# A change to a kernel

A Trainium2 kernel in Tile for eight cores. Each change is traced through the code before it is run; then its result is given, and at the end why.

## The inputs

From the reference program:

~~~python
D_MODEL = 2048
BATCH = 1
SEQ = 256
DEPTH = 1
CHUNK = 64
Q_BLOCK = 128
D_MIX = D_MODEL
A_HEADS = 8
A_DK = 64
A_DV = 2 * A_DK
A_WIDTH = A_HEADS * A_DV
B_HEADS = 4
B_WIDTH = D_MIX - A_WIDTH
B_DV = B_WIDTH // B_HEADS
B_DK = B_DV // 2
GATE_RANK = 16
GATE_TAU = 16.0
N_BUCKETS = 32
MAX_DISTANCE = 256
N_GROUPS = 4
EXPERTS_PER_GROUP = 8
N_EXPERTS = N_GROUPS * EXPERTS_PER_GROUP
TOP_K = 2
D_EXPERT = D_MODEL // 4
MOE_BLOCK = 128
EPS = 1e-6
NEG_INF = -1e30
SZ_QA = A_HEADS * 2 * A_DK
SZ_KA = A_HEADS * 2 * A_DK
SZ_VA = A_WIDTH
SZ_QB = B_HEADS * B_DK
SZ_KB = B_HEADS * B_DK
SZ_VB = B_WIDTH
SZ_RB = B_WIDTH
SZ_ZB = GATE_RANK
D_IN = SZ_QA + SZ_KA + SZ_VA + SZ_QB + SZ_KB + SZ_VB + SZ_RB + SZ_ZB
kernel_name = "hybrid_diffattn_gla_hmoe_block"
_drawn_inputs = setup_float32
def setup_float32(seed: int = 0) -> dict:
    key = jax.random.key(0)
    ks = jax.random.split(key, 26)
    f32 = jnp.float32
    nrm = lambda k, shape, s: jax.random.normal(k, shape, f32) * s
    gain = lambda k, shape: 1.0 + 0.05 * jax.random.normal(k, shape, f32)
    D, L = D_MODEL, DEPTH
    return {
        "x": nrm(ks[0], (BATCH, SEQ, D), 1.0),
        "c": nrm(ks[1], (BATCH, D), 1.0),
        "rel_bias": nrm(ks[2], (N_BUCKETS, A_HEADS), 0.5),
        "w_ada": nrm(ks[3], (L, D, 6 * D), 0.5 * D ** -0.5),
        "b_ada": nrm(ks[4], (L, 6 * D), 0.02),
        "g_pre_mix": gain(ks[5], (L, D)),
        "g_post_mix": gain(ks[6], (L, D)),
        "w_in": nrm(ks[7], (L, D, D_IN), D ** -0.5),
        "w_alpha": nrm(ks[8], (L, GATE_RANK, B_HEADS * B_DK), GATE_RANK ** -0.5),
        "b_alpha": nrm(ks[9], (L, B_HEADS * B_DK), 0.1),
        "lam_q1": nrm(ks[10], (L, A_DK), 0.1),
        "lam_k1": nrm(ks[11], (L, A_DK), 0.1),
        "lam_q2": nrm(ks[12], (L, A_DK), 0.1),
        "lam_k2": nrm(ks[13], (L, A_DK), 0.1),
        "g_sub_a": gain(ks[14], (L, A_DV)),
        "g_norm_b": gain(ks[15], (L, B_DV)),
        "w_out": nrm(ks[16], (L, D_MIX, D), D_MIX ** -0.5),
        "g_pre_ffn": gain(ks[17], (L, D)),
        "g_post_ffn": gain(ks[18], (L, D)),
        "w_router_g": nrm(ks[19], (L, D, N_GROUPS), D ** -0.5),
        "b_router_g": nrm(ks[20], (L, N_GROUPS), 0.01),
        "w_router_e": nrm(ks[21], (L, D, N_EXPERTS), D ** -0.5),
        "b_router_e": nrm(ks[22], (L, N_EXPERTS), 0.01),
        "w1": nrm(ks[23], (L, N_EXPERTS, D, D_EXPERT), D ** -0.5),
        "w3": nrm(ks[24], (L, N_EXPERTS, D, D_EXPERT), D ** -0.5),
        "w2": nrm(ks[25], (L, N_EXPERTS, D_EXPERT, D), D_EXPERT ** -0.5),
    }
def setup_float32(seed=0):
    import zlib
    import numpy as np
    out = dict(_drawn_inputs(seed))
    spreads = {}
    factors = {'lam_q1': 4.51, 'g_post_ffn': 3.868, 'b_router_g': 8.0, 'b_router_e': 3.975}
    for name, (base, spread) in spreads.items():
        noise = np.random.default_rng([zlib.crc32(name.encode()), seed]).standard_normal(out[name].shape)
        drawn = base * np.exp(spread * noise) if base else spread * noise
        out[name] = __import__('jax').numpy.asarray(drawn.astype(out[name].dtype))
    for name, factor in factors.items():
        out[name] = (out[name] * factor).astype(out[name].dtype)
    return out
def setup_inputs():
    return {k: jnp.asarray(v).astype(jnp.bfloat16) for k, v in setup_float32(0).items()}
~~~

## The kernel

This version passes the check below.

~~~python
import numpy as np
from concourse import mybir
import concourse.bass as bass
A = mybir.AluOpType
AF = mybir.ActivationFunctionType
AX = mybir.AxisListType
BF = mybir.dt.bfloat16
F16 = mybir.dt.float16
F32 = mybir.dt.float32
NP_BF = mybir.dt.np(mybir.dt.bfloat16) if hasattr(mybir.dt, "np") else None
G8 = [list(range(8))]
CAP = 64
NBIG = 8
PAD = 73
EPS = 1e-6
def input_shard_spec():
    all8 = ("core_a", "core_b", "hbm")
    quad = ("core_b", "hbm")
    return {
        "w1": (None, all8, None, None),
        "w3": (None, all8, None, None),
        "w2": (None, all8, None, None),
        "w_out": (None, all8, None),
        "rel_bias": (None, quad),
        "w_alpha": (None, None, quad),
        "b_alpha": (None, quad),
    }
def _bucket(rel):
    nb, mx = 16, 8
    n = np.abs(rel)
    nf = np.maximum(n, 1).astype(np.float32)
    large = mx + (np.log(nf / np.float32(mx)) / np.float32(np.log(256 / mx)) * np.float32(nb - mx)).astype(np.int32)
    large = np.minimum(large, nb - 1)
    return np.where(rel > 0, nb, 0) + np.where(n < mx, n, large)
def _constants():
    p = np.arange(128)
    eye = np.eye(128, dtype=np.float32)
    upper = (p[:, None] < p[None, :]).astype(np.float32)
    ones = np.ones((128, 128), np.float32)
    same = (p[:, None] // 64) == (p[None, :] // 64)
    rev = ((p[:, None] > p[None, :]) & same).astype(np.float32) / 16.0
    ind = np.stack([(p // 64 == n).astype(np.float32) / 16.0 for n in range(2)], 1)
    c16 = np.concatenate([eye, upper, ones, rev, ind, eye[::-1]], 1).astype(np.float16)
    blk = (p[:, None] // 4 == p[None, :] // 4).astype(np.float32)
    iota = np.broadcast_to(np.arange(CAP, dtype=np.float32), (128, CAP))
    c32 = np.concatenate([blk, iota], 1).astype(np.float16)
    u = np.arange(384) - 256
    oh = np.zeros((32, 384), np.float32)
    oh[_bucket(u), np.arange(384)] = -1.0
    flag = np.zeros((8, 128, 2), np.float32)
    flag[:4, :, 0] = 1.0
    flag[4:, :, 1] = 1.0
    return c16, c32, oh.astype(np.float16), flag
def kernel(tc, ins, outs):
    nc = tc.nc
    PE, V, S, Q, GP = nc.tensor, nc.vector, nc.scalar, nc.sync, nc.gpsimd
    c16n, c32n, ohn, flagn = _constants()
    c16d = nc.inline_tensor(c16n, name="c16d")
    c32d = nc.inline_tensor(c32n, name="c32d")
    ohd = nc.inline_tensor(ohn, name="ohd")
    flagd = nc.inline_tensor(flagn, name="flagd")
    biasd = nc.dram_tensor("bias_skew", [2 * 384], BF)
    S.preload_act_table_set("natural_log_exp_and_others")
    from contextlib import ExitStack
    with ExitStack() as es:
        pool = es.enter_context(tc.sbuf_pool(name="keep", bufs=1))
        big = es.enter_context(tc.sbuf_pool(name="big", bufs=NBIG))
        pp = es.enter_context(tc.psum_pool(name="pp", bufs=8))
        xhp = es.enter_context(tc.sbuf_pool(name="xhp", bufs=1))
        cur = [pool]
        early = ExitStack()
        late = ExitStack()
        epool = early.enter_context(tc.sbuf_pool(name="early", bufs=1))
        def K(name, shape, dt):
            return pool.tile(shape, dt, name=name)
        def T(name, shape, dt, tag=None, bufs=None):
            return cur[0].tile(shape, dt, name=name, tag=tag or name, bufs=bufs)
        cur[0] = epool
        def B(name, shape, dt=BF):
            return big.tile(shape, dt, name=name, tag="big")
        def P(name, shape, dt=F32):
            return pp.tile(shape, dt, name=name, tag="ps")
        xh = xhp.tile([128, 2, 4096], F16, name="xh", tag="xh")
        xs = xh[:, 1].bitcast(BF).rearrange("p (c f) -> p c f", c=2)
        c16 = K("c16", [128, 642], F16)
        rowc = T("rowc", [16, 128], BF)
        rv = lambda nm: ins[nm][0].rearrange("(r f) -> r f", f=128)
        Q.dma_start(out=rowc[:], in_=rv("c"))
        Q.dma_start(out=c16[:], in_=c16d[:])
        Q.dma_start(out=xs, in_=ins["x"][0].rearrange("(c p) f -> p c f", p=128))
        rows = T("rows", [67, 128], BF)
        rowb = T("rowb", [12, 128], BF)
        relb = T("relb", [32, 2], BF)
        GP.dma_start(out=relb[:], in_=ins["rel_bias"][:, :])
        oh = T("oh", [32, 384], F16)
        GP.dma_start(out=oh[:], in_=ohd[:])
        for i, nm in enumerate(("g_pre_mix", "g_post_mix", "g_pre_ffn", "g_post_ffn")):
            GP.dma_start(out=rows[16 * i : 16 * i + 16, :], in_=rv(nm))
        GP.dma_start(out=rows[64:65, :], in_=ins["g_sub_a"][:, :])
        GP.dma_start(out=rows[65:67, :], in_=rv("g_norm_b"))
        pid = nc.sync.partition_id()
        gpid = nc.gpsimd.partition_id()
        hist = []
        def dep(i, on):
            tc.add_manual_dep(
                i.ins, on.ins.name,
                mybir.DependencyInfo(mybir.DependencyClass.Sync, mybir.DependencyReason.DATA),
                reason="throttle",
            )
        def wdma(out, in_, small=False):
            i = Q.dma_start(out=out, in_=in_)
            back = 4 if small else 2
            if len(hist) >= back:
                dep(i, hist[-back])
            hist.append(i)
            return i
        Q.dma_start(
            out=rowb[:],
            in_=ins["b_ada"][0].rearrange("(j f) -> j f", j=6)[:, bass.ds(pid * 256, 256)].rearrange("j (b f) -> j b f", f=128),
        )
        wada = ins["w_ada"][0].rearrange("(k p) (j f) -> p k j f", p=128, j=6)
        wa1 = B("wa1", [128, 2, 16, 256])
        for j in range(2):
            Q.dma_start(out=wa1[:, j], in_=wada[:, :, j, bass.ds(pid * 256, 256)])
        c32 = K("c32", [128, 256 + CAP], F32)
        flag = K("flag", [128, 2], F32)
        GP.dma_start(out=flag[:], in_=flagd[bass.ds(gpid, 1)].rearrange("a p f -> (a p) f"))
        isb = Q.snap(pid // 4)
        r4 = nc.s_assert_within(Q.snap(pid - isb * 4), 0, 3)
        stp = nc.s_assert_within(Q.snap((256 - isb * 128) * r4), 0, 768)
        off0 = nc.s_assert_within(Q.snap(stp + isb * 3072), 0, 3456)
        off1 = nc.s_assert_within(Q.snap(stp + 128 + isb * 3456), 128, 3968)
        off2 = nc.s_assert_within(Q.snap(1024 + r4 * 256 + isb * 3072), 1024, 4864)
        off3 = nc.s_assert_within(Q.snap(2048 + r4 * 256 + isb * 3072), 2048, 5888)
        ident = c16[:, 0:128]
        upper = c16[:, 128:256]
        ones16 = c16[:, 256:384]
        revm = c16[:, 384:512]
        indm = c16[:, 512:514]
        flip = c16[:, 514:642]
        ident32 = c32[:, 0:128]
        blk4 = c32[:, 128:256]
        iota = c32[:, 256 : 256 + CAP]
        w_in = ins["w_in"][0].rearrange("(k p) f -> p k f", p=128)
        wibt = B("wib", [128, 8192])
        wib = wibt[:, 0 : 16 * 272].rearrange("p (k f) -> p k f", k=16)
        Q.dma_start(out=wib[:, :, 256:272], in_=w_in[:, :, 6144:6160])
        Q.dma_start(out=wib[:, :, 0:256], in_=w_in[:, :, bass.ds(off3, 256)])
        idb = K("idb", [128, 128], BF)
        V.tensor_copy(idb[:], ident)
        psc = P("psc", [128, 16], BF)
        PE.transpose(psc[:, :], rowc[:, :], idb[0:16, 0:16])
        cT = T("cT", [128, 16], F32)
        V.tensor_copy(cT[:], psc[:])
        cT = cT[:]
        sg = T("sg", [128, 16], F32)
        V.tensor_scalar_max(sg[:], cT, -80.0)
        S.activation(sg[:], sg[:], AF.Exp, scale=-1.0)
        V.tensor_scalar_add(sg[:], sg[:], 1.0)
        V.reciprocal(sg[:], sg[:])
        sc = T("sc", [128, 16], F16)
        V.tensor_mul(sc[:], sg[:], cT)
        psb_ = P("psb_", [128, 12], BF)
        PE.transpose(psb_[:, :], rowb[:, :], idb[0:12, 0:12])
        bada = K("bada", [128, 12], F32)
        V.tensor_copy(bada[:], psb_[:])
        bada1, bada2 = bada[:, 0:4], bada[:, 4:12]
        bvs = T("bvs", [2, 384], BF)
        bt0 = T("bt0", [128, 2, 128], BF)
        bt1 = T("bt1", [128, 2, 256], BF)
        GP.memset(bt0[64:128, :, 64:128], 1e30)
        GP.memset(bt1[64:128, :, 192:256], 1e30)
        st = T("st", [128, 2], F32)
        xn = xh[:, 0].rearrange("p (c f) -> p c f", c=2)
        S.activation(xn[:, 0, :], xs[:, 0, :], AF.Square, accum_out=st[:, 0:1])
        V.scalar_tensor_tensor(
            out=xn[:, 1, :], in0=xs[:, 1, :], scalar=1.0, in1=xs[:, 1, :], op0=A.mult, op1=A.mult, accum_out=st[:, 1:2]
        )
        def rstd(out, ss, n, name):
            V.tensor_scalar(out=out, in0=ss, scalar1=1.0 / n, scalar2=EPS, op0=A.mult, op1=A.add)
            S.activation(out, out, AF.Ln)
            S.activation(out, out, AF.Exp, scale=-0.5)
        rx = T("rx", [128, 2], F32)
        rstd(rx[:], st[:], 2048, "rx")
        for c in range(2):
            V.tensor_scalar(out=xn[:, c, :], in0=xs[:, c, :], scalar1=rx[:, c : c + 1], scalar2=None, op0=A.mult)
        pb = P("pb", [2, 384])
        PE.matmul(pb[:], lhsT=relb[:], rhs=oh[:], start=True, stop=True)
        S.copy(bvs[:], pb[:])
        S.dma_start(out=biasd[:].rearrange("(h f) -> h f", h=2), in_=bvs[:])
        pa = P("pa", [128, 4])
        for j in range(2):
            for b in range(2):
                for k in range(16):
                    PE.matmul(
                        pa[:, 2 * j + b : 2 * j + b + 1], lhsT=wa1[:, j, k, b * 128 : (b + 1) * 128],
                        rhs=sc[:, k : k + 1], start=k == 0, stop=k == 15,
                    )
        a1 = T("a1", [128, 4], F32)
        a1i = V.tensor_add(a1[:], pa[:], bada1)
        a1g = T("a1g", [128, 8, 4], F32)
        def exchange(stream, pairs, **kw):
            with tc.collective(
                replica_groups=G8, shared_outs=[sy for _, _, sy in pairs], sems=len(pairs), stream=stream
            ) as cc:
                incs = []
                for (o, i, sy), sem in zip(pairs, cc.sems):
                    incs.append(cc.remote_dma_broadcast_einops(o, i, remote_sem=sem, **kw))
                for (o, i, sy), sem, inc in zip(pairs, cc.sems, incs):
                    cc.wait_inc(sem, inc, acquire=[sy])
        exchange("s0", [(a1g[:], a1[:], a1g[:])], repeat="R p f -> S p R f")
        tick = T("tick", [1, 1], F32)
        ti = GP.tensor_copy(tick[:], a1[0:1, 0:1])
        wsrc = T("wsrc", [128, 512], F16)
        V.tensor_scalar(out=wsrc[:], in0=xn[:, 0, 0:512], scalar1=a1[:, 0:1], scalar2=None, op0=A.mult)
        psv = P("psv", [128, 67], BF)
        pvi = PE.transpose(psv[:, :], rows[:, :], idb[0:67, 0:67])
        dep(pvi, a1i)
        vec = K("vec", [128, 67], F32)
        V.tensor_copy(vec[:], psv[:])
        gpreT, gpmT, gpfT, gqfT = (vec[:, 16 * i : 16 * i + 16] for i in range(4))
        warm = P("warm", [128, 512])
        for i in range(6):
            PE.matmul(warm[:], lhsT=ident, rhs=wsrc[:], start=True, stop=True)
        amul = T("amul", [128, 8, 2], F32)
        ami = V.scalar_tensor_tensor(
            out=amul[:], in0=a1g[:, :, 2:4], scalar=1.0, in1=gpreT.rearrange("p (r b) -> p r b", b=2), op0=A.add, op1=A.mult
        )
        for b, bt, nk in ((0, bt0, 128), (1, bt1, 256)):
            for q in range(2):
                nq = nk - 64 * q
                o = 256 - 128 * b - 127 + 64 * q
                src = bass.AP(biasd[:].tensor, o, [[1, 64], [384, 2], [1, nq]])
                dep(GP.dma_start(out=bt[64 * q : 64 * q + 64, :, 0:nq], in_=src), ami)
        wia = B("wia", [128, 16, 512])
        i = wdma(wia[:, :, 256:512], w_in[:, :, bass.ds(off2, 256)])
        dep(i, ti)
        wdma(wia[:, :, 0:128], w_in[:, :, bass.ds(off0, 128)])
        wdma(wia[:, :, 128:256], w_in[:, :, bass.ds(off1, 128)])
        c32h = T("c32h", [128, 128 + CAP], F16)
        dep(GP.dma_start(out=c32h[:], in_=c32d[:]), ami)
        dep(GP.tensor_copy(c32[:, 0:128], ident), ami)
        GP.tensor_copy(c32[:, 128:], c32h[:])
        wa2 = [B(f"wa2{i}", [128, 2, 16, 256]) for i in range(2)]
        for j in range(4):
            wdma(wa2[j // 2][:, j % 2], wada[:, :, 2 + j, bass.ds(pid * 256, 256)])
        wout = xh[:, 0].bitcast(BF).rearrange("p (c f) -> p c f", c=2)
        lamr = T("lamr", [128, 4, 64], BF)
        for i, nm in enumerate(("lam_q1", "lam_k1", "lam_q2", "lam_k2")):
            dep(GP.dma_start(out=lamr[:, i, :], in_=ins[nm][0:1, :].broadcast_to([128, 64])), ami)
        wal = T("wal", [17, 128], BF)
        dep(GP.dma_start(out=wal[0:16, :], in_=ins["w_alpha"][0]), ami)
        dep(GP.dma_start(out=wal[16:17, :], in_=ins["b_alpha"][:, :]), ami)
        w13 = []
        w2c = []
        def load_w13(e):
            r = []
            for nm in ("w1", "w3"):
                t = B(f"{nm}_{e}", [128, 16, 512])
                src = ins[nm][0, e].rearrange("(k p) f -> p k f", p=128)
                for h in range(8):
                    wdma(t[:, 2 * h : 2 * h + 2, :], src[:, 2 * h : 2 * h + 2, :], True)
                r.append(t)
            w13.append(r)
        def load_w2(n):
            t = B(f"w2_{n}", [128, 4, 4, 512])
            for e in range(4):
                src = ins["w2"][0, e].rearrange("(f p) d -> p f d", p=128)
                for h in range(2):
                    wdma(t[:, e, 2 * h : 2 * h + 2], src[:, 2 * h : 2 * h + 2, n * 512 : (n + 1) * 512], True)
            w2c.append(t)
        hT = xh[:, 1].rearrange("p (k t) -> p k t", k=16)
        for k4 in range(4):
            pt = P("pt", [128, 4, 256], F16)
            for i in range(4):
                k = 4 * k4 + i
                for c in range(2):
                    PE.transpose(pt[:, i, c * 128 : (c + 1) * 128], xn[:, c, k * 128 : (k + 1) * 128], ident)
            for i in range(4):
                k = 4 * k4 + i
                am, sh = amul[:, k // 2, k % 2 : k % 2 + 1], a1g[:, k // 2, k % 2 : k % 2 + 1]
                if k % 8 not in (1, 4, 6):
                    hti = V.tensor_scalar(out=hT[:, k, :], in0=pt[:, i, :], scalar1=am, scalar2=sh, op0=A.mult, op1=A.add)
                else:
                    S.activation(hT[:, k, :], pt[:, i, :], AF.Identity, scale=am, bias=sh)
        wdma(wout, ins["w_out"][0].rearrange("(c p) f -> p c f", p=128))
        for e in range(4):
            load_w13(e)
        qkT = T("qkT", [128, 4, 256], F16)
        kvb = T("kvb", [128, 2, 384], F16)
        vA = T("vA", [128, 2, 256], F16)
        z16 = T("z16", [128, 2, 16], F16)
        zT = T("zT", [32, 256], F16)
        GP.memset(zT[:], 1.0)
        sr = T("sr", [128, 2, 256], F32)
        for c in range(2):
            ps = P("psb", [128, 272])
            for k in range(16):
                PE.matmul(ps[:], lhsT=hT[:, k, c * 128 : (c + 1) * 128], rhs=wib[:, k, :], start=k == 0, stop=k == 15)
            V.tensor_copy(z16[:, c, :], ps[:, 256:272])
            V.tensor_copy(vA[:, c, :], ps[:, 0:256])
        pzt = P("pzt", [16, 2, 128], F16)
        lastpe = [None]
        def proj(b):
            ps = P("ps", [128, 256])
            for k in range(16):
                lastpe[0] = PE.matmul(ps[:], lhsT=wia[:, k, b * 128 : (b + 1) * 128], rhs=hT[:, k, :], start=k == 0, stop=k == 15)
            if b < 2:
                V.tensor_scalar(out=qkT[:, b, :], in0=ps[:], scalar1=qs[:, 0:1], scalar2=None, op0=A.mult)
            else:
                S.copy(qkT[:, b, :], ps[:])
        qs = T("qs", [128, 1], F32)
        dep(V.tensor_scalar(out=qs[:], in0=flag[:, 0:1], scalar1=-0.125, scalar2=flag[:, 1:2], op0=A.mult, op1=A.add), hti)
        proj(2)
        for c in range(2):
            PE.transpose(pzt[:, c, :], z16[:, c, :], ident)
        zi = V.tensor_copy(zT[0:16, :], pzt[:].rearrange("p c f -> p (c f)"))
        pal = P("pal", [128, 2, 128])
        for c in range(2):
            PE.matmul(pal[:, c, :], lhsT=zT[0:17, c * 128 : (c + 1) * 128], rhs=wal[:], start=True, stop=True)
        proj(3)
        xo = K("xo", [128, 4, 128], BF)
        xsrc = ins["x"][0].rearrange("(c s j) (n t f) -> c t s j n f", c=2, s=8, n=4, t=4)
        for c in range(2):
            for t in range(4):
                i = GP.dma_start(
                    out=xo[4 * c + t :: 8, :, :],
                    in_=xsrc[c, t, bass.ds(gpid, 1)].rearrange("a j n f -> (a j) n f"),
                )
                dep(i, zi)
        na = T("na", [128, 2, 128], F32)
        S.activation(na[:], pal[:], AF.Abs)
        S.activation(na[:], na[:], AF.Exp, scale=-1.0)
        S.activation(na[:], na[:], AF.Ln, bias=1.0)
        la = T("la", [128, 2, 128], F16)
        V.scalar_tensor_tensor(out=la[:], in0=pal[:], scalar=0.0, in1=na[:], op0=A.min, op1=A.subtract)
        prv = P("prv", [128, 2, 128])
        PE.matmul(prv[:], lhsT=revm, rhs=la[:], start=True, stop=True)
        ptt = P("ptt", [128, 4])
        for c in range(2):
            PE.matmul(ptt[:, 2 * c : 2 * c + 2], lhsT=la[:, c, :], rhs=indm, start=True, stop=True)
        proj(0)
        er = T("er", [128, 2, 128], F32)
        S.activation(er[:], prv[:], AF.Exp)
        dec = T("dec", [128, 4], F32)
        S.activation(dec[:], ptt[:], AF.Exp)
        proj(1)
        lt = T("lt", [128, 2, 64], F32)
        i = GP.tensor_tensor(out=lt[:], in0=lamr[:, 0::2, :], in1=lamr[:, 1::2, :], op=A.mult)
        dep(i, zi)
        ld = T("ld", [128, 2], F32)
        V.tensor_reduce(ld[:], lt[:], AX.X, A.add)
        S.activation(ld[:], ld[:], AF.Exp)
        nlam = T("nlam", [128, 1], F32)
        GP.tensor_scalar(out=nlam[:], in0=ld[:, 1:2], scalar1=ld[:, 0:1], scalar2=-0.2, op0=A.subtract, op1=A.add)
        gsel = T("gsel", [128, 2], F32)
        ga = T("ga", [128, 1], F32)
        i = GP.tensor_scalar(out=ga[:], in0=vec[:, 64:65], scalar1=flag[:, 0:1], scalar2=0.8, op0=A.mult, op1=A.mult)
        dep(i, zi)
        GP.tensor_scalar(out=gsel[:], in0=vec[:, 65:67], scalar1=flag[:, 1:2], scalar2=ga[:, 0:1], op0=A.mult, op1=A.add)
        mx = T("mx", [128, 2, 2, 2], F32)
        sm = T("sm", [128, 2, 2, 2], F32)
        pe_ = {}
        def scores(b, m):
            bt, nk = ((bt0, 128), (bt1, 256))[b]
            ps = P("pss", [128, 2, nk])
            for j in range(2):
                PE.matmul(ps[:, j, :], lhsT=flip, rhs=bt[:, j, :], start=True, stop=False)
                lastpe[0] = PE.matmul(
                    ps[:, j, :], lhsT=qkT[64 * m : 64 * m + 64, j, b * 128 : (b + 1) * 128],
                    rhs=qkT[64 * m : 64 * m + 64, 2 + j, 0:nk], start=False, stop=True,
                )
            V.tensor_reduce(mx[:, m, b, :], ps[:], AX.X, A.min)
            pr = T(f"pr{m}{b}", [128, 2, nk], F16)
            for j in range(2):
                S.activation(
                    pr[:, j, :], ps[:, j, :], AF.Exp, scale=-1.0, bias=mx[:, m, b, j : j + 1],
                    accum_out=sm[:, m, b, j : j + 1],
                )
            pe_[m, b] = pr
        wre = T("wre", [16, 4096], BF)
        wrg = T("wrg", [16, 512], BF)
        for t, nm in ((wre, "w_router_e"), (wrg, "w_router_g")):
            dep(GP.dma_start(out=t[:], in_=ins[nm][0].rearrange("(k p) e -> k (p e)", p=128)), zi)
        pa2 = P("pa2", [128, 8])
        def ada2(j):
            for b in range(2):
                for k in range(16):
                    i = PE.matmul(
                        pa2[:, 2 * j + b : 2 * j + b + 1], lhsT=wa2[j // 2][:, j % 2, k, b * 128 : (b + 1) * 128],
                        rhs=sc[:, k : k + 1], start=k == 0, stop=k == 15,
                    )
                    if b + k == 0:
                        dep(i, lastpe[0])
        for b, m in ((1, 0), (1, 1), (0, 0), (0, 1)):
            scores(b, m)
        pkv_ = P("pkvT", [128, 2, 3, 128], F16)
        for b in (2, 3, 1):
            for c in range(2):
                PE.transpose(pkv_[:, c, b - 1, :], qkT[:, b, c * 128 : (c + 1) * 128], ident)
        kd = T("kd", [128, 2, 128], F16)
        V.tensor_copy(kvb[:, 0].rearrange("p (b f) -> p b f", b=3), pkv_[:, 0])
        V.tensor_copy(kvb[:, 1].rearrange("p (b f) -> p b f", b=3), pkv_[:, 1])
        V.tensor_mul(kd[:], kvb[:, :, 0:128], er[:])
        ada2(0)
        ada2(1)
        kv = []
        for h in range(2):
            ps = P("pkv", [128, 2, 256])
            for c in range(2):
                lastpe[0] = PE.matmul(
                    ps[:, c, :], lhsT=kd[64 * h : 64 * h + 64, c, :], rhs=kvb[64 * h : 64 * h + 64, c, 128:384],
                    start=True, stop=True,
                )
            kv.append(ps)
        ada2(2)
        stt = T("stt", [128, 4, 256], F32)
        s16 = T("s16", [128, 4, 256], F16)
        oB = []
        def state(n):
            c, h = n // 2, n % 2
            if n == 0:
                V.tensor_copy(stt[:, 0, :], kv[0][:, 0, :])
            else:
                V.scalar_tensor_tensor(
                    out=stt[:, n, :], in0=stt[:, n - 1, :], scalar=dec[:, n : n + 1], in1=kv[h][:, c, :], op0=A.mult, op1=A.add
                )
            S.activation(s16[:, n, :], stt[:, n, :], AF.Copy, scale=128.0 ** -0.5)
        for n in range(4):
            state(n)
        srf = sr[:].rearrange("p c f -> p (c f)")
        vf = vA[:].rearrange("p c f -> p (c f)")
        S.activation(srf, vf, AF.Exp, scale=-1.0)
        V.tensor_scalar_min(srf, srf, 2.0 ** 60)
        S.activation(srf, srf, AF.Ln, bias=1.0)
        S.activation(srf, srf, AF.Exp, scale=-1.0)
        GP.tensor_tensor(out=srf, in0=srf, in1=vf, op=A.mult)
        rc = T("rc", [128, 2, 2, 2], F32)
        V.reciprocal(rc[:].rearrange("p a b c -> p (a b c)"), sm[:].rearrange("p a b c -> p (a b c)"))
        V.tensor_scalar(
            out=rc[:, 1].rearrange("p b c -> p (b c)"), in0=rc[:, 1].rearrange("p b c -> p (b c)"),
            scalar1=nlam[:, 0:1], scalar2=None, op0=A.mult,
        )
        pdt = P("pdt", [128, 2, 3, 128], F16)
        for b, nk in ((1, 256), (0, 128)):
            for j in range(2):
                t = T(f"t{b}{j}", [128, nk], F16)
                V.tensor_scalar(out=t[:], in0=pe_[1, b][:, j, :], scalar1=rc[:, 1, b, j : j + 1], scalar2=None, op0=A.mult)
                pd = T(f"pd{b}{j}", [128, nk], F16)
                V.scalar_tensor_tensor(
                    out=pd[:], in0=pe_[0, b][:, j, :], scalar=rc[:, 0, b, j : j + 1], in1=t[:], op0=A.mult, op1=A.add
                )
                if b == 0 and j == 0:
                    ada2(3)
                for k in range(b + 1):
                    lastpe[0] = PE.transpose(pdt[:, j, b + k, :], pd[:, k * 128 : (k + 1) * 128], ident)
        for c in range(2):
            po = P("poB", [128, 256])
            for h in range(2):
                n = 2 * c + h
                PE.matmul(
                    po[64 * h : 64 * h + 64, :], lhsT=qkT[:, 0, n * 64 : n * 64 + 64], rhs=s16[:, n, :], start=True, stop=True
                )
            oB.append(po)
        pdT = T("pdT", [128, 2, 3, 128], F16)
        for j in range(2):
            pdi = (V.tensor_copy if j else S.copy)(pdT[:, j], pdt[:, j])
        ssq = T("ssq", [128, 2, 3], F32)
        a2 = T("a2", [128, 8], F32)
        dep(V.tensor_add(a2[:], pa2[:], bada2), pdi)
        a2g = K("a2g", [128, 8, 8], F32)
        exchange("s1", [(a2g[:], a2[:], a2g[:])], repeat="R p f -> S p R f")
        junk = T("junk", [128, 256], F16)
        for c in range(2):
            S.activation(junk[:], oB[c][:], AF.Square, accum_out=ssq[:, c, 2:3])
        oA = []
        for b in range(2):
            ps = P("poA", [128, 256])
            for j in range(2):
                for k in range(b + 1):
                    lastpe[0] = PE.matmul(
                        ps[:, j * 128 : (j + 1) * 128], lhsT=pdT[:, j, b + k, :],
                        rhs=vA[:, k, j * 128 : (j + 1) * 128], start=k == 0, stop=k == b,
                    )
            oA.append(ps)
        ptr = P("ptr", [128, 36, 16], BF)
        for e in range(36):
            w_ = wrg[:, e::4] if e < 4 else wre[:, e - 4 :: 32]
            i = PE.transpose(ptr[:, e, :], w_, idb[0:16, 0:16])
            if e == 0:
                dep(i, lastpe[0])
        rs = T("rs", [128, 2, 3], F32)
        def head_rstd(sl, n, fl_):
            t = rs[:, :, sl]
            V.tensor_scalar(out=t, in0=ssq[:, :, sl], scalar1=1.0 / n, scalar2=EPS, op0=A.mult, op1=A.add)
            S.activation(t, t, AF.Ln)
            S.activation(t, t, AF.Exp, scale=-0.5)
            V.tensor_scalar(out=t, in0=t, scalar1=flag[:, fl_ : fl_ + 1], scalar2=None, op0=A.mult)
        head_rstd(slice(2, 3), 256, 1)
        tbs = []
        for c in range(2):
            tb = T(f"tb{c}", [128, 256], F32)
            V.scalar_tensor_tensor(out=tb[:], in0=oB[c][:], scalar=rs[:, c, 2:3], in1=sr[:, c, :], op0=A.mult, op1=A.mult)
            tbs.append(tb)
        for c in range(2):
            for j in range(2):
                S.activation(junk[:, 0:128], oA[c][:, j * 128 : (j + 1) * 128], AF.Square, accum_out=ssq[:, c, j : j + 1])
        head_rstd(slice(0, 2), 128, 0)
        pmx = P("pmx", [128, 2, 2, 128], F16)
        for c in range(2):
            tb = tbs[c]
            om = T(f"om{c}", [128, 256], F16)
            for j in range(2):
                V.scalar_tensor_tensor(
                    out=om[:, j * 128 : (j + 1) * 128], in0=oA[c][:, j * 128 : (j + 1) * 128], scalar=rs[:, c, j : j + 1],
                    in1=tb[:, j * 128 : (j + 1) * 128], op0=A.mult, op1=A.add,
                )
                lastpe[0] = PE.transpose(pmx[:, j, c, :], om[:, j * 128 : (j + 1) * 128], ident)
        mixT = K("mixT", [128, 2, 256], F16)
        for j in range(2):
            mxi = V.tensor_scalar(
                out=mixT[:, j, :], in0=pmx[:, j].rearrange("p c f -> p (c f)"), scalar1=gsel[:, j : j + 1], scalar2=None, op0=A.mult
            )
        av = a2g[:].rearrange("p r (j b) -> p j r b", j=4)
        gt = T("gt", [128, 4, 16], F32)
        g16 = lambda t: t.rearrange("p (r b) -> p r b", b=2)
        gtr = gt[:].rearrange("p v (r b) -> p v r b", b=2)
        GP.tensor_tensor(out=gtr[:, 0], in0=av[:, 0], in1=g16(gpmT), op=A.mult)
        GP.tensor_copy(gtr[:, 1], av[:, 1])
        GP.tensor_scalar(out=gtr[:, 2], in0=av[:, 2], scalar1=1.0, scalar2=None, op0=A.add)
        GP.tensor_tensor(out=gtr[:, 2], in0=gtr[:, 2], in1=g16(gpfT), op=A.mult)
        GP.tensor_tensor(out=gtr[:, 3], in0=av[:, 3], in1=g16(gqfT), op=A.mult)
        hi = T("hi", [128, 4, 16], F16)
        lo = T("lo", [128, 4, 16], F16)
        GP.tensor_copy(hi[:], gt[:])
        GP.tensor_tensor(out=lo[:], in0=gt[:], in1=hi[:], op=A.subtract)
        wide = []
        for part, eng in ((hi, GP), (lo, GP)):
            w0 = 8 * len(wide)
            t = hT[:, w0 : w0 + 8, :].rearrange("p a b -> p (a b)").rearrange("p (v j t) -> p v j t", v=16, j=32)
            eng.tensor_copy(t, part[:].rearrange("p v (n t) -> p (v n) t", t=4).unsqueeze(2).to_broadcast([128, 16, 32, 4]))
            wide.append(t)
        wr = K("wr", [128, 16, 36], F32)
        brr = K("brr", [32, 36], BF)
        i = GP.dma_start(out=brr[:, 0:4], in_=ins["b_router_g"][0:1, :].broadcast_to([32, 4]))
        dep(i, zi)
        i = GP.dma_start(out=brr[:, 4:36], in_=ins["b_router_e"][0:1, :].broadcast_to([32, 32]))
        dep(i, zi)
        wri = S.copy(wr[:].rearrange("p k e -> p e k"), ptr[:])
        dep(wri, mxi)
        early.close()
        cur[0] = late.enter_context(tc.sbuf_pool(name="late", bufs=1, reuse_waits="tile"))
        yo, rsv = [], []
        for n in range(4):
            yt = T(f"yo{n}", [128, 2, 512], F16)
            for c in range(2):
                ps = P("pyo", [128, 512])
                for b in range(2):
                    PE.matmul(
                        ps[:], lhsT=mixT[:, b, c * 128 : (c + 1) * 128], rhs=wout[:, b, n * 512 : (n + 1) * 512],
                        start=b == 0, stop=b == 1,
                    )
                (V.tensor_copy if c else S.copy)(yt[:, c, :], ps[:])
            yo.append(yt)
            rsv.append(T(f"rsv{n}", [128, 8, 128], F16))
        def modulation():
            res = []
            for v, nm in enumerate(("g1", "shf", "g2", "g3")):
                ps = P("pgx", [128, 4, 128])
                for n in range(4):
                    for i, part in enumerate(wide):
                        lt_ = part[:, 4 * v + n].rearrange("p a b -> p (a b)")
                        PE.matmul(ps[:, n, :], lhsT=lt_, rhs=ident, start=i == 0, stop=i == 1)
                t = K(nm, [128, 4, 128], F32)
                (V.tensor_copy if v % 2 else S.copy)(t[:], ps[:])
                res.append(t)
            return res
        def scatter_reduce(stream, srcs, dsts):
            pairs = []
            for s_, d_ in zip(srcs, dsts):
                o = d_[:].rearrange_multi_partition("(j c t) r f -> j c t r f", j=16, c=2, t=4)
                pairs.append((o, s_[:].rearrange("p c (t f) -> p c t f", t=4), o.to_physical()))
            exchange(stream, pairs, rearrange="R (S j) c t f -> S j c t R f")
        for n in range(4):
            scatter_reduce(f"s{n % 2}", yo[n : n + 1], rsv[n : n + 1])
        g1, shf, g2, g3 = modulation()
        y1 = P("y1", [128, 4, 128])
        for n in range(4):
            for r in range(8):
                PE.matmul(y1[:, n, :], lhsT=ident, rhs=rsv[n][:, r, :], start=r == 0, stop=r == 7)
        sq5 = T("sq5", [128, 512], F16)
        def group_rstd(out, src, name):
            ss = T(name + "s", [128, 1], F32)
            S.activation(sq5[:], src, AF.Square, accum_out=ss[:])
            ps = P("pgr", [128, 1])
            PE.matmul(ps[:], lhsT=blk4, rhs=ss[:], start=True, stop=True)
            rstd(out, ps[:], 2048, name)
        fl = lambda t: t.rearrange("p n f -> p (n f)")
        r1 = T("r1", [128, 1], F32)
        group_rstd(r1[:], fl(y1[:]), "r1")
        x2 = T("x2", [128, 4, 128], F32)
        V.tensor_mul(fl(x2[:]), fl(y1[:]), fl(g1[:]))
        V.scalar_tensor_tensor(out=fl(x2[:]), in0=fl(x2[:]), scalar=r1[:, 0:1], in1=fl(xo[:]), op0=A.mult, op1=A.add)
        r2 = T("r2", [128, 1], F32)
        group_rstd(r2[:], fl(x2[:]), "r2")
        h2 = T("h2", [128, 4, 128], F32)
        V.tensor_mul(fl(h2[:]), fl(x2[:]), fl(g2[:]))
        V.scalar_tensor_tensor(out=fl(h2[:]), in0=fl(h2[:]), scalar=r2[:, 0:1], in1=fl(shf[:]), op0=A.mult, op1=A.add)
        h16, hg = [], []
        for n in range(4):
            t = T(f"h16{n}", [128, 128], F16)
            GP.tensor_copy(t[:], h2[:, n, :])
            h16.append(t)
            hg.append(T(f"hg{n}", [128, 2, 512], F16, tag=f"hg{n}"))
        def gather(stream, srcs, dsts):
            pairs = []
            for s_, d_ in zip(srcs, dsts):
                i = s_[:].rearrange_multi_partition("(j c t) f -> j c t f", j=16, c=2, t=4)
                o = d_[:].rearrange("p c (t f) -> p c t f", t=4)
                pairs.append((o, i, d_[:].rearrange("p c f -> p (c f)")))
            exchange(stream, pairs, repeat="R j c t f -> S (R j) c t f")
        ph = P("ph", [128, 4, 128])
        for n in range(4):
            PE.transpose(ph[:, n, :], h2[:, n, :], ident32)
        h2T = T("h2T", [128, 4, 128], F32)
        V.tensor_copy(h2T[:, 0:2, :], ph[:, 0:2, :])
        S.copy(h2T[:, 2:4, :], ph[:, 2:4, :])
        pl = P("pl", [32, 36])
        for n in range(4):
            for t in range(4):
                PE.matmul(
                    pl[:], lhsT=h2T[:, n, t::4], rhs=wr[:, 4 * n + t, :], start=n + t == 0, stop=n + t == 6
                )
        warm2 = P("warm", [128, 128])
        for i in range(81):
            PE.matmul(warm2[:], lhsT=ident, rhs=h16[0][:], start=True, stop=True)
        lg = T("lg", [32, 36], F32)
        V.tensor_add(lg[:], pl[:], brr[:])
        gm = T("gm", [32, 8], F32)
        V.tensor_reduce(gm[:, 0:1], lg[:, 0:4], AX.X, A.max)
        V.tensor_scalar(out=gm[:, 1:2], in0=gm[:, 0:1], scalar1=-1.0, scalar2=None, op0=A.mult)
        ge = T("ge", [32, 4], F32)
        S.activation(ge[:], lg[:, 0:4], AF.Exp, bias=gm[:, 1:2], accum_out=gm[:, 2:3])
        gs = T("gs", [32, 4], F32)
        V.tensor_scalar(out=gs[:], in0=lg[:, 0:4], scalar1=gm[:, 0:1], scalar2=None, op0=A.is_ge)
        V.tensor_scalar(out=gs[:], in0=gs[:], scalar1=1e30, scalar2=-1e30, op0=A.mult, op1=A.add)
        em = T("em", [32, 4, 8], F32)
        V.tensor_tensor(
            out=em[:], in0=lg[:, 4:36].rearrange("p (g e) -> p g e", g=4), in1=gs[:].unsqueeze(2).to_broadcast([32, 4, 8]), op=A.add
        )
        emf = em[:].rearrange("p g e -> p (g e)")
        t8 = T("t8", [32, 8], F32)
        V.max(t8[:], emf)
        V.tensor_scalar(out=gm[:, 3:4], in0=t8[:, 0:1], scalar1=-1.0, scalar2=None, op0=A.mult)
        ex = T("ex", [32, 32], F32)
        S.activation(ex[:], emf, AF.Exp, bias=gm[:, 3:4])
        S.activation(gm[:, 4:5], t8[:, 1:2], AF.Exp, bias=gm[:, 3:4])
        V.tensor_scalar(out=gm[:, 5:6], in0=gm[:, 4:5], scalar1=1.0, scalar2=gm[:, 2:3], op0=A.add, op1=A.mult)
        V.reciprocal(gm[:, 6:7], gm[:, 5:6])
        cw = T("cw", [32, 32], F32)
        V.scalar_tensor_tensor(out=cw[:], in0=emf, scalar=t8[:, 1:2], in1=ex[:], op0=A.is_ge, op1=A.mult)
        V.tensor_scalar(out=cw[:], in0=cw[:], scalar1=gm[:, 6:7], scalar2=None, op0=A.mult)
        gather("s0", h16, hg)
        cwl = T("cwl", [128, 2, 4], F32)
        ci = cw[:].rearrange_multi_partition("(j c) e -> j c e", j=16, c=2)
        exchange("s1", [(cwl[:], ci, cwl[:])], rearrange="R j c (S e) -> S (R j) c e")
        mk = T("mk", [128, 2, 4], F16)
        V.tensor_scalar(out=mk[:], in0=cwl[:], scalar1=0.0, scalar2=None, op0=A.is_gt)
        ppos = P("ppos", [128, 2, 4])
        PE.matmul(ppos[:, 0, :], lhsT=upper, rhs=mk[:, 0, :], start=True, stop=True)
        PE.matmul(ppos[:, 1, :], lhsT=ones16, rhs=mk[:, 0, :], start=True, stop=False)
        PE.matmul(ppos[:, 1, :], lhsT=upper, rhs=mk[:, 1, :], start=False, stop=True)
        pos = T("pos", [128, 2, 4], F32)
        off = T("off", [128, 2, 4], F32)
        V.tensor_scalar(out=off[:], in0=mk[:], scalar1=-1024.0, scalar2=1024.0, op0=A.mult, op1=A.add)
        V.tensor_add(pos[:], ppos[:], off[:])
        pcnt = P("pcnt", [128, 4])
        for c in range(2):
            PE.matmul(pcnt[:], lhsT=ones16, rhs=mk[:, c, :], start=c == 0, stop=c == 1)
        cnt = T("cnt", [128, 1], F32)
        V.tensor_reduce(cnt[:], pcnt[:], AX.X, A.max)
        cnti = T("cnti", [1, 1], mybir.dt.int32)
        V.tensor_copy(cnti[:], cnt[0:1, :])
        sg_ = T("sgt", [128, 2, 4, CAP], F16)
        sw = T("sw", [128, 2, 4, CAP], F16)
        for c in range(2):
            V.tensor_tensor(
                out=sg_[:, c], in0=iota.unsqueeze(1).to_broadcast([128, 4, CAP]),
                in1=pos[:, c].unsqueeze(2).to_broadcast([128, 4, CAP]), op=A.is_equal,
            )
        for c in range(2):
            for e in range(4):
                GP.tensor_scalar(
                    out=sw[:, c, e, :], in0=sg_[:, c, e, :], scalar1=cwl[:, c, e : e + 1], scalar2=None, op0=A.mult,
                )
        hTg = hT
        for k2 in range(8):
            ps = P("phg", [128, 2, 256])
            for i in range(2):
                k = 2 * k2 + i
                n, t = k // 4, k % 4
                for c in range(2):
                    PE.matmul(
                        ps[:, i, :], lhsT=hg[n][:, c, t * 128 : (t + 1) * 128],
                        rhs=sg_[:, c].rearrange("p a b -> p (a b)"), start=c == 0, stop=c == 1,
                    )
            (V.tensor_copy if k2 % 2 else S.copy)(hTg[:, 2 * k2 : 2 * k2 + 2, :], ps[:])
            if k2 == 3:
                ET = mybir.EngineType
                most = nc.values_load(cnti[0:1, 0:1], engines=[ET.PE, ET.Activation, ET.DVE, ET.Pool], min_val=0, max_val=256)
        for n in range(4):
            GP.memset(yo[n][:], 0.0)
        with tc.If(most > 64, preferred_fallthrough_block=True):
            for i in range(PAD):
                PE.matmul(warm2[:, 0:64], lhsT=ident, rhs=ident[:, 0:64], start=True, stop=True)
            cwx = T("cwx", [128, 2, 4], F32)
            V.scalar_tensor_tensor(out=cwx[:], in0=pos[:], scalar=64.0, in1=cwl[:], op0=A.is_ge, op1=A.mult)
            hTx = xh[:, 0].rearrange("p (k t) -> p k t", k=16)
            for k in range(16):
                ps = P("phx", [128, 256], F16)
                for c in range(2):
                    PE.transpose(ps[:, c * 128 : (c + 1) * 128], hg[k // 4][:, c, (k % 4) * 128 : (k % 4 + 1) * 128], ident)
                (V.tensor_copy if k % 2 else S.copy)(hTx[:, k, :], ps[:])
            hx = h2T[:].rearrange("p n f -> p (n f)").bitcast(F16).rearrange("p (f t) -> p f t", f=4)
            for e in range(4):
                for f in range(4):
                    pab = []
                    for i in range(2):
                        ps = P("pabx", [128, 256])
                        for k in range(16):
                            PE.matmul(ps[:], lhsT=w13[e][i][:, k, f * 128 : (f + 1) * 128], rhs=hTx[:, k, :], start=k == 0, stop=k == 15)
                        pab.append(ps)
                    sl = T(f"slx{e}{f}", [128, 256], F32, tag="sl", bufs=2)
                    S.activation(sl[:], pab[0][:], AF.Exp, scale=-1.0)
                    V.tensor_scalar_min(sl[:], sl[:], 2.0 ** 60)
                    S.activation(sl[:], sl[:], AF.Ln, bias=1.0)
                    S.activation(sl[:], sl[:], AF.Exp, scale=-1.0)
                    V.tensor_mul(sl[:], sl[:], pab[0][:])
                    V.tensor_mul(hx[:, f, :], sl[:], pab[1][:])
                src = ins["w2"][0, e].rearrange("(f p) d -> p f d", p=128)
                for n in range(4):
                    wx = [hg[2 * (n % 2) + h] for h in range(2)]
                    for h in range(2):
                        GP.dma_start(out=wx[h][:].bitcast(BF), in_=src[:, 2 * h : 2 * h + 2, n * 512 : (n + 1) * 512])
                    for c in range(2):
                        ps = P("pyx", [128, 512])
                        for f in range(4):
                            PE.matmul(
                                ps[:], lhsT=hx[:, f, c * 128 : (c + 1) * 128], rhs=wx[f // 2][:, f % 2, :].bitcast(BF),
                                start=f == 0, stop=f == 3,
                            )
                        V.scalar_tensor_tensor(
                            out=yo[n][:, c, :], in0=ps[:], scalar=cwx[:, c, e : e + 1], in1=yo[n][:, c, :], op0=A.mult, op1=A.add
                        )
        for n in range(4):
            load_w2(n)
        pst = P("pst", [128, 2, 2, 128], F16)
        for c in range(2):
            for pr in range(2):
                PE.transpose(pst[:, pr, c, :], sw[:, c, 2 * pr : 2 * pr + 2, :].rearrange("p a b -> p (a b)"), ident)
        swT = T("swT", [128, 2, 2, 128], F16)
        V.tensor_copy(swT[:], pst[:])
        hid = []
        for e in range(4):
            pab = []
            for i in range(2):
                ps = P("pab", [128, 4, CAP])
                for f in range(4):
                    for k in range(16):
                        PE.matmul(
                            ps[:, f, :], lhsT=w13[e][i][:, k, f * 128 : (f + 1) * 128],
                            rhs=hTg[:, k, e * CAP : (e + 1) * CAP], start=k == 0, stop=k == 15,
                        )
                pab.append(ps)
            sl = T(f"sl{e}", [128, 4, CAP], F32, tag="sl", bufs=2)
            S.activation(sl[:], pab[0][:], AF.Exp, scale=-1.0)
            V.tensor_scalar_min(sl[:], sl[:], 2.0 ** 60)
            S.activation(sl[:], sl[:], AF.Ln, bias=1.0)
            S.activation(sl[:], sl[:], AF.Exp, scale=-1.0)
            V.tensor_mul(sl[:], sl[:], pab[0][:])
            hd = T(f"hid{e}", [128, 4, CAP], F16)
            V.tensor_mul(hd[:], sl[:], pab[1][:])
            hid.append(hd)
        y2 = P("y2", [128, 4, 128])
        yg = T("yg", [128, 4, 128], F32)
        ss3 = T("ss3", [128, 4], F32)
        pg3 = P("pgr", [128, 1])
        def chain(i):
            if order[0] is not None:
                dep(i, order[0])
        order = [None]
        def owner_sum(n):
            for r in range(8):
                i = PE.matmul(y2[:, n, :], lhsT=ident, rhs=rsv[n][:, r, :], start=r == 0, stop=r == 7)
                if r == 0:
                    chain(i)
            order[0] = i
            S.activation(sq5[:, 0:128], y2[:, n, :], AF.Square, accum_out=ss3[:, n : n + 1])
            V.tensor_mul(yg[:, n, :], y2[:, n, :], g3[:, n, :])
        yc, pys = {}, {}
        def expert_out(n, pr, part=None):
            if part in (None, 0):
                yc[n, pr] = P("pyc", [128, 512])
            ps = yc[n, pr]
            fi = [(f, i) for f in range(4) for i in range(2)] if part is None else [(f, part) for f in range(4)]
            for f, i in fi:
                m = PE.matmul(
                    ps[64 * i : 64 * i + 64, :], lhsT=hid[2 * pr + i][:, f, :], rhs=w2c[n][:, 2 * pr + i, f, :],
                    start=f == 0, stop=f == 3,
                )
                if (f, i) == fi[0]:
                    chain(m)
            order[0] = m
            if part in (None, 1):
                t = T(f"yc{n}{pr}", [128, 512], F16, tag=f"yc{pr}", bufs=2)
                S.copy(t[:], ps[:])
                yc[n, pr] = t
        def combine(n, pr):
            if pr == 0:
                pys[n] = [P("pys", [128, 512]) for c in range(2)]
                if n == 3:
                    for c in range(2):
                        PE.matmul(pys[n][c][:], lhsT=ident, rhs=yo[n][:, c, :], start=True, stop=False)
            for c in range(2):
                m = PE.matmul(
                    pys[n][c][:], lhsT=swT[:, pr, c, :], rhs=yc[n, pr][:], start=n < 3 and pr == 0, stop=pr == 1
                )
                if c == 0:
                    chain(m)
            order[0] = m
            if pr == 1:
                yt = yo[n]
                if n < 3:
                    for c in range(2):
                        V.tensor_add(yt[:, c, :], pys[n][c][:], yt[:, c, :])
                else:
                    S.copy(yt[:, 0, :], pys[n][0][:])
                    V.tensor_copy(yt[:, 1, :], pys[n][1][:])
                scatter_reduce(f"s{n % 2}", yo[n : n + 1], rsv[n : n + 1])
        expert_out(0, 0)
        expert_out(0, 1)
        combine(0, 0)
        for n in range(1, 4):
            expert_out(n, 0)
            combine(n - 1, 1)
            if n < 3:
                expert_out(n, 1)
                combine(n, 0)
            else:
                combine(3, 0)
                owner_sum(0)
                expert_out(3, 1, 0)
                expert_out(3, 1, 1)
                owner_sum(1)
        combine(3, 1)
        owner_sum(2)
        owner_sum(3)
        for n in range(4):
            PE.matmul(pg3[:], lhsT=blk4, rhs=ss3[:, n : n + 1], start=n == 0, stop=n == 3)
        r3 = T("r3", [128, 1], F32)
        rstd(r3[:], pg3[:], 2048, "r3")
        fo, of = [], []
        for n in range(4):
            o = T(f"fo{n}", [128, 128], BF)
            V.scalar_tensor_tensor(out=o[:], in0=yg[:, n, :], scalar=r3[:, 0:1], in1=x2[:, n, :], op0=A.mult, op1=A.add)
            fo.append(o)
            of.append(T(f"of{n}", [128, 2, 512], BF, tag=f"hg{n}"))
        gather("s3", fo, of)
        od = outs[0][0].rearrange("(c p) f -> p c f", p=128)
        for n in range(4):
            Q.dma_start(out=od[:, :, n * 512 : (n + 1) * 512], in_=of[n][:])
        late.close()
~~~

## The check

Each version is built for the chip and then run in the instruction-level simulator with its race detector on. The run must end, and the outputs must be finite and agree with the reference within bounds. A version can fail by a data race, a semaphore race, a deadlock, NaN or inf, wrong values, a read of memory that it has not written, or a refusal by the build. The simulator fills memory that was never written with NaN and refuses most reads of bytes that still belong to an earlier tile. Tile gives a tile its slot at its first write; tiles of one tag take their slots in the order in which the code first writes them, while other ready work may be reordered; a deadlock over slots is found when the kernel is built.

## Change 1, to the kernel above

~~~diff
--- before.py
+++ after.py
@@ -1,6 +1,7 @@
 import numpy as np
 from concourse import mybir
 import concourse.bass as bass
+from concourse.libnrt import PhysicalAddress, get_dma_mask_from_physical, logical_to_physical_core_id
 A = mybir.AluOpType
 AF = mybir.ActivationFunctionType
 AX = mybir.AxisListType
@@ -59,6 +60,7 @@
     c32d = nc.inline_tensor(c32n, name="c32d")
     ohd = nc.inline_tensor(ohn, name="ohd")
     flagd = nc.inline_tensor(flagn, name="flagd")
+    obuf = nc.dram_tensor("gathered", [256, 2048], BF)
     biasd = nc.dram_tensor("bias_skew", [2 * 384], BF)
     S.preload_act_table_set("natural_log_exp_and_others")
     from contextlib import ExitStack
@@ -859,14 +861,31 @@
             PE.matmul(pg3[:], lhsT=blk4, rhs=ss3[:, n : n + 1], start=n == 0, stop=n == 3)
         r3 = T("r3", [128, 1], F32)
         rstd(r3[:], pg3[:], 2048, "r3")
-        fo, of = [], []
-        for n in range(4):
-            o = T(f"fo{n}", [128, 128], BF)
-            V.scalar_tensor_tensor(out=o[:], in0=yg[:, n, :], scalar=r3[:, 0:1], in1=x2[:, n, :], op0=A.mult, op1=A.add)
+        fo = []
+        for h in range(2):
+            o = T(f"fo{h}", [128, 2, 128], BF)
+            sl2 = slice(2 * h, 2 * h + 2)
+            V.scalar_tensor_tensor(
+                out=fl(o[:]), in0=fl(yg[:, sl2, :]), scalar=r3[:, 0:1], in1=fl(x2[:, sl2, :]), op0=A.mult, op1=A.add
+            )
             fo.append(o)
-            of.append(T(f"of{n}", [128, 2, 512], BF, tag=f"hg{n}"))
-        gather("s3", fo, of)
-        od = outs[0][0].rearrange("(c p) f -> p c f", p=128)
-        for n in range(4):
-            Q.dma_start(out=od[:, :, n * 512 : (n + 1) * 512], in_=of[n][:])
+        rows_of = obuf[:].rearrange("(c r j) (h n t f) -> r h j c t n f", c=2, r=8, h=2, n=2, t=4)
+        with tc.collective(replica_groups=G8, shared_outs=[obuf[:]], sems=1, stream="s3") as cc:
+            for arm in tc.SwitchCoreId([mybir.EngineType.Pool]):
+                me = arm.logical % 8
+                first = logical_to_physical_core_id(arm.logical - me, arm.node_id_4, trn_type="TRN2")
+                to = PhysicalAddress.from_phys(first, node_id=arm.node_id_4)
+                for h in range(2):
+                    cc.remote_dma(
+                        rows_of[me, h], fo[h][:], remote_sem=cc.sems[0], pid=to.pnc, routing_id=to.rid,
+                        dma_engine_mask=get_dma_mask_from_physical(arm.pa.phys, first),
+                    )
+                if me == 0:
+                    total = 0
+                    for r in range(8):
+                        phys = logical_to_physical_core_id(arm.logical + r, arm.node_id_4, trn_type="TRN2")
+                        total += 2 * bin(get_dma_mask_from_physical(phys, first)).count("1")
+                    cc.wait_inc(cc.sems[0], total, acquire=[obuf[:]])
+        for c in range(2):
+            Q.dma_start(out=outs[0][0, c * 128 : (c + 1) * 128, :], in_=obuf[c * 128 : (c + 1) * 128, :])
         late.close()
~~~

### Trace

1. The diff, in order.
   - An import adds `PhysicalAddress`, `get_dma_mask_from_physical` and `logical_to_physical_core_id`.
   - A DRAM tensor `obuf`, [256, 2048] BF, is declared beside `biasd`.
   - Tiles `fo0..fo3` [128, 128] become `fo0, fo1` [128, 2, 128] BF.
   - Tiles `of0..of3`, tags `hg0..hg3`, disappear with `gather("s3", fo, of)`.
   - A hand-written collective on stream `s3` has one semaphore, a switch over core ids on Pool, two `remote_dma` per core, and one `wait_inc` under `if me == 0`.
   - Four output DMAs from `of[n]` become two from `obuf`.

2. The final elementwise operation. For h = 0, `sl2` is 0..1, and for h = 1 it is 2..3. `fl(yg[:, sl2, :])` merges two adjacent 128-wide blocks into 256 columns; `fl(x2[:, sl2, :])` and `fl(o[:])` give 256 too. All three are in SBUF from partition 0, the scalar `r3[:, 0:1]` is fp32, and the output is bf16 in SBUF. `yg` is written by `V.tensor_mul(yg[:, n, :], ...)` in `owner_sum(0..3)`, all four called before. `x2` is complete since the mixing half. Operands are legal and written.

3. Space. `fo` takes 2 × 512 = 1024 bytes per partition, against 4 × 256 = 1024 before. The `of` tiles shared the `hg` tags, so dropping them frees nothing that another tile needs. `sl2` does not collide with a later use of a name. No space question remains.

4. Do the destination indices match the owner's rows? The owner layout is partition p = 8j + 4c + t, as in `xo[4 * c + t :: 8, :, :]`, with token c·128 + r·16 + j and feature n·512 + t·128 + f. `rows_of` splits rows as (c r j) with r = 8, j = 16, and columns as (h n t f) with h = n = 2, t = 4, f = 128.
   - First: me = 0, h = 0, p = 0, n = 0 gives row 0, column 0.
   - Middle: me = 3, h = 1, p = 45, hence j = 5, c = 1, t = 1, and n = 0: row 128 + 48 + 5 = 181, column 1024 + 128 = 1152. The tile block is n = 2, t = 1, which also gives 1152.
   - Last: me = 7, p = 127, h = 1, n = 1: row 255, column 1024 + 512 + 384 + 0..127 = 1920..2047.
   
   The layout is right and each element is named once per sender.

5. Shapes of the transfer. The destination `rows_of[me, h]` is [16, 2, 4, 2, 128] and the source `fo[h][:]` is [128, 2, 128]; both hold 32768 elements and walk them in the same order. The source partition comes from dim 0 with one row as its step, and the last dimension is contiguous on both sides. Whether `remote_dma` wants equal ranks is not shown by the printed lines, and the Trainium skill does not say. This stays a small residual risk.

6. Who receives? `first` is computed from `arm.logical - me`. For logical 0, me = 0, it is core 0; for logical 3, me = 3, it is 0; for logical 7 it is 0. `to` is always the physical place of the group's first core. So the sixteen transfers, two from each of eight cores, all land in core 0's `obuf`. Core 0 sends to itself too, filling rows 0..15 and 128..143. No line sends anything to cores 1..7.

7. The count. Each sender uses mask `get_dma_mask_from_physical(arm.pa.phys, first)` for both halves. The waiter, arm logical 0, sums for r = 0..7 `2 * popcount` of the mask from that core to `first`. That matches if each participating engine posts one increment, which is the model the Trainium skill gives in "DMA: Bandwidth & Descriptors": each engine's last descriptor is a strongly ordered +1, and only the full count means that all data landed. The wait is for the whole total, so sixteen transfers sharing one semaphore do not let a partial sum pass.

8. Could this hang or race on core 0? The wait is met by all eight senders, each of which reaches its send without waiting on core 0's `wait_inc`. `obuf` has no earlier reader or writer, so no peer's write overtakes an old access. `acquire=[obuf[:]]` orders the `Q.dma_start` reads behind the wait. The two reads cover rows 0..127 and 128..255, both inside the acquired range. Core 0 closes. The semaphore on cores 1..7 receives no increment and nobody waits on it there.

9. The removed block's waits. `exchange` ran `cc.wait_inc(sem, inc, acquire=[sy])` for every pair on every core, so each core had its own `of` tiles filled by a broadcast. In the new code the wait exists only in the arm with `me == 0`, and the broadcast is now a send to one core. What do the other seven arms leave behind? Two sends and nothing else.

10. The last reads. `for c in range(2): Q.dma_start(out=outs[0][0, c * 128 : (c + 1) * 128, :], in_=obuf[...])` stands outside the switch and outside `if me == 0`, so every core runs it. Who writes `obuf` on core 3 before this? The declaration `nc.dram_tensor("gathered", ...)` brings no contents; step 6 shows that no remote write targets core 3; no local DMA names `obuf`. The copy on core 3 moves 2 × 128 × 2048 bf16 values that were never written. The same holds for cores 1, 2, 4, 5, 6 and 7.

11. What do those bytes hold? The check says that never-written memory is filled with NaN, so the DMA would move NaN into `outs[0]` of seven cores, both for c = 0 and c = 1. The copy's operands are in bounds and belong to no earlier tile. A comparison that took core 0's output alone would see a complete and correct result; no printed line says that the outputs of the others are ignored, and the check speaks of outputs that must be finite.

12. Weighing. Layout, count, ordering on core 0 and space hold. The shape rank in step 5 is only a possibility. The copy of an unfilled `obuf` on seven cores happens on every schedule. The forecast is NaN in the outputs of cores 1..7, with an unwritten-read report as the near neighbour, and a pass only if core 0 alone is compared.

Verdict before the run: it produces NaN or inf (chance of passing: 35 in 100).

### Result

The version produced NaN or inf.

~~~text
concourse.bass_interp.WorkerFailure: Worker process crashed during simulation: 2 (exit code 1), 3 (exit code 1), 4 (exit code 1), 5 (exit code 1), 6 (exit code 1), 7 (exit code 1), 8 (exit code 1)
Worker 2 raised bass_rust.NonfiniteError: gathered has 262144 nan elements, 100%
(The other workers' errors are in this exception's `raised`, and on stderr.)
~~~

## Trying a fix

Steps 6, 10 and 11 found it. Workers 2 to 8 are the seven cores whose `obuf`, named "gathered", receives nothing; the 262144 NaN elements that worker 2 reports are 128 × 2048, one copy's rows. Each core needs all eight senders' rows in its own `obuf`.

~~~diff
--- before.py
+++ after.py
@@ -874,17 +874,18 @@
             for arm in tc.SwitchCoreId([mybir.EngineType.Pool]):
                 me = arm.logical % 8
-                first = logical_to_physical_core_id(arm.logical - me, arm.node_id_4, trn_type="TRN2")
-                to = PhysicalAddress.from_phys(first, node_id=arm.node_id_4)
-                for h in range(2):
-                    cc.remote_dma(
-                        rows_of[me, h], fo[h][:], remote_sem=cc.sems[0], pid=to.pnc, routing_id=to.rid,
-                        dma_engine_mask=get_dma_mask_from_physical(arm.pa.phys, first),
-                    )
-                if me == 0:
-                    total = 0
-                    for r in range(8):
-                        phys = logical_to_physical_core_id(arm.logical + r, arm.node_id_4, trn_type="TRN2")
-                        total += 2 * bin(get_dma_mask_from_physical(phys, first)).count("1")
-                    cc.wait_inc(cc.sems[0], total, acquire=[obuf[:]])
+                peers = [
+                    logical_to_physical_core_id(arm.logical - me + r, arm.node_id_4, trn_type="TRN2") for r in range(8)
+                ]
+                for dst in peers:
+                    to = PhysicalAddress.from_phys(dst, node_id=arm.node_id_4)
+                    for h in range(2):
+                        cc.remote_dma(
+                            rows_of[me, h], fo[h][:], remote_sem=cc.sems[0], pid=to.pnc, routing_id=to.rid,
+                            dma_engine_mask=get_dma_mask_from_physical(arm.pa.phys, dst),
+                        )
+                total = 0
+                for phys in peers:
+                    total += 2 * bin(get_dma_mask_from_physical(phys, peers[me])).count("1")
+                cc.wait_inc(cc.sems[0], total, acquire=[obuf[:]])
         for c in range(2):
             Q.dma_start(out=outs[0][0, c * 128 : (c + 1) * 128, :], in_=obuf[c * 128 : (c + 1) * 128, :])
~~~

Every core now sends both halves to all eight cores, so each `obuf` gets sixteen disjoint writes covering 256 rows, and each arm announces the sum of the masks aimed at its own core. The copies after the join wait for the largest announced total. The new risk is that masks of pairs not used before, or the routing of sixteen sends per core, may not match what the count assumes; the first failure may also have hidden a fault in the DRAM sends. Chance of passing: 72 in 100.

The patched version passed the check.

The run confirms that every core's `obuf` is filled before its two copies; the patched version was not run on a chip. The patch cures the fault. It gives up the single receiver: each core now makes sixteen sends instead of two. "Each core needs all eight senders' rows" holds only while every core copies; limiting the two `Q.dma_start` copies to core 0 would remove the failing reads. It would also leave `outs[0]` of the other seven cores unwritten.

## Why change 1 failed

The simulator fills memory that was never written with NaN, by the check's own description, and here it refused the read of `gathered`, which nothing had written and which was all NaN. A wait orders such a read but supplies no bytes: the join pads the other arms up to the largest announced count, so the seven cores' copies are released without data.

Before the change, the broadcast in `gather("s3", fo, of)` filled every core's own `of` tiles, and each core waited for its own.

On a chip the seven cores would copy leftover bytes to their outputs, while core 0's result is complete (not run).

The trace in hindsight. Steps 6 and 10 decided it, and both hold.

Step 8 is false in "The semaphore on cores 1..7 receives no increment and nobody waits on it there". No peer raises it there, but the join pads those arms up to the announced count, and the copies after the join wait for it. Step 9's "Two sends and nothing else" misses the same padding.

Step 11 is false in "the DMA would move NaN into `outs[0]` of seven cores, both for c = 0 and c = 1": the simulator raised at the read of `gathered`, within one copy. For the same reason step 12's "a pass only if core 0 alone is compared" is false, since the read fails before any outputs are compared.

The patched version keeps the shapes of the transfers and the counting rule, and its pass settles step 5's doubt about ranks and bears out step 7's count.

To carry over. When a broadcast to all cores becomes a send to one core, check that every later read of the destination buffer is also limited to that core, or that something else fills the buffer on each core that still reads it. A wait announced in one arm puts no data into the others' buffers.
